# A change to a kernel

A Trainium2 kernel in raw Bass. Each change is traced through the code before it is run; then its result is given, and at the end why.

## The inputs

From the reference program:

~~~python
D_MODEL = 1024
BATCH = 1
SEQ = 256
DEPTH = 2
N_A = DEPTH // 2
N_B = DEPTH - N_A
D_FF = 2816
LRU_WIDTH = D_MODEL
LRU_BLOCKS = 4
LRU_BW = LRU_WIDTH // LRU_BLOCKS
CONV_W = 4
LRU_C = 8.0
N_HEADS = 16
HEAD_DIM = 64
D_ATTN = N_HEADS * HEAD_DIM
Q_BLOCK = 128
EPS = 1e-6
GRID_W = 64
CTX_LEN = 256
FOUR_GROUPS = 4
FOUR_GC = D_MODEL // 8
FOUR_WIDTH = FOUR_GROUPS * FOUR_GC
NA_HEADS = 8
NA_HEAD_DIM = D_MODEL // 16
NA_WIDTH = NA_HEADS * NA_HEAD_DIM
NA_WIN_ROWS = 8
NA_WIN_COLS = 16
POOL_SIZES = (2, 4, 8, 16)
POOL_GC = D_MODEL // len(POOL_SIZES)
MLP_HIDDEN = 4 * D_MODEL
N_MOD = 6
RMS_EPS = 1e-6
N_EVEN = (DEPTH + 1) // 2
N_ODD = DEPTH // 2
_drawn_inputs = setup_inputs
def setup_inputs(seed=0):
    out = dict(first_inputs(seed))
    for name, value in second_inputs(seed + 1).items():
        if name != "x":
            out[name + "_2"] = value
    return out
def setup_inputs(seed=0):
    import zlib
    import numpy as np
    out = dict(_drawn_inputs(seed))
    spreads = {}
    factors = {'ffn1_norm': 8.0,
     'mix_norm': 4.568,
     'a_b_r': 8.0,
     'a_b_i': 8.0,
     'kv_norm': 5.112,
     'k_norm': 8.0,
     'q_norm': 8.0,
     'ffn2_norm': 8.0,
     'norm1_g_2': 7.466,
     'norm2_g_2': 14.7,
     'q_norm_g_2': 24.853,
     'k_norm_g_2': 8.0,
     'rpb_2': 64.0,
     'pool_scale_2': 28.168}
    for name, (base, spread) in spreads.items():
        noise = np.random.default_rng([zlib.crc32(name.encode()), seed]).standard_normal(out[name].shape)
        drawn = base * np.exp(spread * noise) if base else spread * noise
        out[name] = __import__('jax').numpy.asarray(drawn.astype(out[name].dtype))
    for name, factor in factors.items():
        out[name] = (out[name] * factor).astype(out[name].dtype)
    return out
~~~

## The kernel

This version passes the check below. Parts that the changes do not touch are left out, as marked.

~~~python
from contextlib import ExitStack
import numpy as np
from concourse import bass, mybir
F32 = mybir.dt.float32
F32R = mybir.dt.float32r
ALU = mybir.AluOpType
ACT = mybir.ActivationFunctionType
AX_X = mybir.AxisListType.X
P = 128
D = 1024
T = 256
NC = D // P
# ... lines 13 to 17 left out
HD = 64
# ... lines 19 to 21 left out
UNIT = 1024
RING = 8
AHEAD = 6
LAG = 2
GROUPS = [(0, 0), (0, 1), (0, 4), (0, 5), (0, 2), (0, 3), (0, 6), (0, 7), (0, 8), (0, 9), (0, 10), (0, 11)]
# ... lines 27 to 29 left out
CTX_GROUPS = [[0, 1], [4, 5]]
# ... lines 31 to 54 left out
assert UNITS % RING == 0
# ... lines 56 to 73 left out
SPLIT = []
for _c in range(UNITS):
    SPLIT.append((SPLIT[-1] if SPLIT else 0) + (_c not in MOD_UNIT))
# ... lines 77 to 115 left out
class Signals:
    def __init__(self, sem):
# ... lines 118 to 126 left out
        self.hi_ready = sem("hi_ready")
        self.lo_ready = sem("lo_ready")
        self.unit_used = sem("unit_used")
# ... lines 130 to 250 left out
def build(nc, stream, x_in, ctx_in, small, consts, late, poolmat, tab, out):
    with ExitStack() as es:
        def sb(name, cols, dt=F32):
            return es.enter_context(nc.sbuf_tensor(name, [P, cols], dt))
        raw = sb("raw", RING * UNIT)
        w_hi = sb("w_hi", RING * UNIT, F32R)
        w_lo = sb("w_lo", RING * UNIT, F32R)
# ... lines 258 to 273 left out
        u_both, u_hi = u_all[:, :, 0:2 * T], u_all[:, :, T:3 * T]
# ... lines 275 to 310 left out
        def u_lo(k, t0=0, t1=None):
            t1 = t0 + T if t1 is None else t1
            at = 0 if t0 < T else 2 * T
            return u_all[:, k, at + t0:at + t1]
        def half(b):
            return slice(b * 512, (b + 1) * 512)
        def bank2(b):
            return psum[:, b, :].rearrange("p (k t) -> p k t", k=2)
# ... lines 319 to 322 left out
        S = Signals(sem)
        raw_landed = [sem(f"raw_landed{n}") for n in range(RING // 2)]
# ... lines 325 to 327 left out
        def _(sp):
            sp.dma_start(prm[:, :], small).then_inc(S.params_in, 16)
            def load(pair, src, i=0):
                slot = pair % (RING // 2)
                sp.dma_start(raw[:, 2 * slot * UNIT:2 * (slot + 1) * UNIT], src).then_inc(raw_landed[slot], 16)
            for pair in range(RING // 2):
# ... lines 334 to 339 left out
            with sp.Fori(1, UNITS // RING) as i:
                for slot in range(RING // 2):
                    sp.wait_ge(S.lo_ready, RING * i + 2 * slot + 2 - RING)
                    load(slot, stream[i * (RING // 2) + slot])
            sp.wait_ge(S.out_done, 4 * 16)
        @block.gpsimd
        def _(pool):
# ... lines 347 to 364 left out
            def sum_groups(name):
                for g in HOME[name]:
                    l, at = GROUPS[g][0], 4 * GROUPS[g][1]
                    pool.wait_ge(S.lo_ready, last_unit(g) + 1)
                    group_sum(mod_acc[MOD_ACC[g]], S.mod_summed, g + 1, mod[:, l, at:at + 4, 0], S.mod_in, g + 1)
                    for f in range(2):
                        if g == CTX_GROUPS[f][-1]:
                            for n in range(2):
                                at = 4 * GROUPS[CTX_GROUPS[f][n]][1]
                                group_sum(ctx_acc[n], S.ctx_summed, 2 * f + n + 1, mod[:, 0, at:at + 4, 1], S.ctx_mod_in, 2 * f + n + 1)
            pool.wait_ge(S.hi_ready, 4)
# ... lines 376 to 398 left out
        def _(act):
            sc = nc.scalar
            nxt = [0]
            def split_hi(c):
                if c in MOD_UNIT:
                    return
                slot = c % RING
                act.wait_ge(raw_landed[slot // 2], 16 * (c // RING + 1))
                before = [n for n in range(c - RING, -1, -RING) if n not in MOD_UNIT]
                if before:
                    act.wait_ge(S.unit_used, SPLIT[before[0]] + 1)
                u = slice(slot * UNIT, (slot + 1) * UNIT)
                sc.activation(w_hi[:, u], raw[:, u], ACT.Copy).then_inc(S.hi_ready, 1)
# ... lines 412 to 432 left out
            def gain_operand(gain, name, norm=True, early=0, t0=0):
                for b in range(4):
                    x_updated(name, b)
                    for k in (2 * b, 2 * b + 1):
                        sc.activation(u_hi[:, k, t0:t0 + T], x[:, k, :], ACT.Identity, scale=col(gain, k))\
# ... lines 438 to 449 left out
            def normed_operand(n, shift):
                for k in range(NC):
                    act.wait_ge(S.full_ready, NC * n + k + 1)
                    sc.activation(u_hi[:, k, 0:T], ck(buf[3])[:, k, :], ACT.Identity, bias=shift(k))\
                      .then_inc(S.operand_hi, 1)
            def swiglu(name):
# ... lines 456 to 465 left out
                for j in range(FFS - 2):
                    hidden(j, unit_at(name, "down", j) if j >= 2 else 0)
                    pump_to(c0 + RING + j if j < 2 else unit_at(name, "down", j))
# ... lines 469 to 474 left out
            def context_hi(k):
                act.wait_ge(S.ctx_full, k + 1)
                sc.activation(u_hi[:, k, T:2 * T], ck(buf[3])[:, k, :], ACT.Identity, bias=part(0, 0, k, 1))\
                  .then_inc(S.ctx_hi, 1)
            def shift_operand(l):
                sc.activation(u_hi[:, :, T:TS], part(l, 3).unsqueeze(2).broadcast_to([P, NC, 2]), ACT.Copy)\
                  .then_inc(S.shift_hi, 1)
            def mlp_hi(name, gain, b):
                x_updated(name, b)
                for k in (2 * b, 2 * b + 1):
                    sc.activation(u_hi[:, k, 0:T], x[:, k, :], ACT.Identity, scale=ty(gain, k)).then_inc(S.operand_hi, 1)
# ... lines 486 to 488 left out
            def sqrelu(name):
# ... lines 490 to 492 left out
                def pumped(j):
                    return min(unit_at(name, "up", j + 1) + 1 + RING + int(name == "mlp0" and j < MLS - 3), last - 1 - 2 * (j == MLS - 2)) if j + 1 < MLS else last - 1
# ... lines 495 to 507 left out
                for j in range(MLS):
                    hidden(j)
                    if j == 0:
                        pump_to(c0 + RING)
                    elif j == 1:
                        pump_to(c0 + 5 + RING)
                    else:
                        pump_to(pumped(j))
                    if name == "mlp0" and j == 4:
                        sc.activation(u_hi[:, :, TS:TS + 2], part(1, 0).unsqueeze(2).broadcast_to([P, NC, 2]), ACT.Copy)\
                          .then_inc(S.pool_shift_hi, 1)
            def first_hi(b):
                x_updated("start", b)
                for k in (2 * b, 2 * b + 1):
                    sc.activation(u_hi[:, k, 0:T], x[:, k, :], ACT.Identity, scale=col("ffn1_0", k))\
# ... lines 523 to 550 left out
            def xc_hi(b):
                act.wait_ge(S.conv_tap, 2 * (CONV - 1) * (b + 1))
                sc.activation(u_hi[:, 2 * b:2 * b + 2, T:2 * T], xc[:, 2 * b:2 * b + 2, :], ACT.Copy)\
                  .then_inc(S.xc_hi, 1)
            def r_gate(n):
# ... lines 556 to 558 left out
                for k in (2 * n, 2 * n + 1):
                    sc.activation(r[:, k, :], bank2(n)[:, k % 2, :], ACT.Tanh, bias=ty("brh", k), scale=0.5).then_inc(S.r_read, 1)
            def i_gate(n):
                act.wait_ge(S.i_ready, n + 1)
                for k in (2 * n, 2 * n + 1):
                    sc.activation(ig[:, k, :], bank2(n)[:, k % 2, :], ACT.Tanh, bias=ty("bih", k), scale=0.5).then_inc(S.i_read, 1)
# ... lines 565 to 580 left out
            def y_hi(b):
                act.wait_ge(S.lru_y, b + 1)
                sc.activation(u_hi[:, 2 * b:2 * b + 2, 0:T], ck(buf[1])[:, 2 * b:2 * b + 2, :], ACT.Copy)\
# ... lines 584 to 694 left out
            def attended_hi(g):
                act.wait_ge(S.o_ready, g + 1)
                sc.activation(u_hi[:, g, 0:T], psum[:, 5, T:2 * T], ACT.Copy).then_inc(S.operand_hi, 1)
# ... lines 698 to 746 left out
            def four_hi(g):
                act.wait_ge(S.dft3, g + 1)
                sc.activation(u_hi[:, g, 0:T], psum[:, 7, 0:T], ACT.Copy).then_inc(S.operand_hi, 1)
# ... lines 750 to 785 left out
            def na_hi(m):
                act.wait_ge(S.na_o, m + 1)
                sc.activation(u_hi[:, 4 + m, 0:T], bank2(7)[:, m % 2, :], ACT.Copy).then_inc(S.operand_hi, 1)
# ... lines 789 to 838 left out
        def _(dve):
# ... lines 840 to 846 left out
            def split_lo(c):
# ... lines 848 to 850 left out
                dve.wait_ge(S.hi_ready, SPLIT[c])
                u = slice((c % RING) * UNIT, (c % RING + 1) * UNIT)
                ve.tensor_tensor(w_lo[:, u], raw[:, u], w_hi[:, u].bitcast(F32), ALU.subtract).then_inc(S.lo_ready, 1)
# ... lines 854 to 862 left out
            def modulate(c, g, q):
                dve.wait_ge(raw_landed[(c % RING) // 2], 16 * (c // RING + 1))
# ... lines 865 to 874 left out
                w = [raw[:, (c % RING) * UNIT + kk * 512:(c % RING) * UNIT + (kk + 1) * 512] for kk in range(2)]
# ... lines 876 to 913 left out
            def update_x(name, coef=None, banks=range(4)):
                for b in banks:
# ... lines 916 to 919 left out
                    else:
                        for k in (2 * b, 2 * b + 1):
                            ins = ve.scalar_tensor_tensor(x[:, k, :], bank2(b)[:, k % 2, :], coef(k), x[:, k, :],
# ... lines 923 to 984 left out
            def swiglu(name):
                c0, h0 = AT[name], STEPS[name]
                def hidden(j, between=0):
                    dve.wait_ge(S.up_ready, h0 + j + 1)
                    b, both = UP_BANK[j], t2.rearrange("p (k t) -> p k t", k=2)
                    if j < PLAIN:
                        ve.tensor_tensor(both, bank2(b), over2(rstd[:, :]), ALU.mult).then_inc(S.up_scaled, 1)
# ... lines 992 to 1004 left out
                for j in range(FFS - 2):
                    hidden(j, unit_at(name, "down", j) - 1 if j >= 3 else 0)
                    pump_to(c0 + RING + j if j < 2 else unit_at(name, "down", j) - 1)
# ... lines 1008 to 1022 left out
            def add_bias(l, at, end, c=0):
                link(ve.tensor_tensor(mod[:, l, at:end, c], mod[:, l, at:end, c],
                                      prm[:, COL["bmod"] + 48 * l + at:COL["bmod"] + 48 * l + end], ALU.add))
# ... lines 1026 to 1029 left out
            def sqrelu(name):
# ... lines 1031 to 1033 left out
                def pumped(j):
                    return min(unit_at(name, "up", j + 1) + 1 + RING, last - 1 - 2 * (j == MLS - 2)) if j + 1 < MLS else last - 1
                def scaled(j, dst, shift, bank):
                    dve.wait_ge(S.up_ready, h0 + j + 1)
                    ve.tensor_copy(ty(shift, n=2).unsqueeze(2), psum[:, bank:bank + 2, T:T + 1])
                    ve.tensor_tensor(dst.rearrange("p (k t) -> p k t", k=2), psum[:, bank:bank + 2, 0:T],
# ... lines 1040 to 1057 left out
                for j in range(MLS):
                    hidden(j)
                    if j == 0:
                        scaled(2, third, "s_third", 2)
                        pump_to(c0 + RING)
                    elif j == 1:
                        pump_to(c0 + 5 + RING)
# ... lines 1065 to 1094 left out
            for b in range(4):
                acc_ready("rec", b)
                ve.tensor_tensor(pad[:, 2 * b:2 * b + 2, CONV - 1:], bank2(b), over2(rstd[:, :]), ALU.mult)\
                  .then_inc(S.acc_read, 1)
            xc = ck(buf[0])
            def xc_lo(b):
                dve.wait_ge(S.xc_hi, b + 1)
                ve.tensor_tensor(u_lo(slice(2 * b, 2 * b + 2), T), xc[:, 2 * b:2 * b + 2, :],
# ... lines 1103 to 1127 left out
            def read_gate(b):
                acc_ready("gate", b)
                ve.tensor_tensor(ck(buf[1])[:, 2 * b:2 * b + 2, :], bank2(4 + b), over2(rstd[:, :]), ALU.mult)\
# ... lines 1131 to 1142 left out
            def y_lo(b):
                dve.wait_ge(S.operand_hi, NC * OPS["y"] + 2 * b + 2)
                ve.tensor_tensor(u_lo(slice(2 * b, 2 * b + 2)), ck(buf[1])[:, 2 * b:2 * b + 2, :],
# ... lines 1146 to 1274 left out
            def weight_argument(g):
                dve.wait_ge(S.cum_ready, g + 1)
                z = by_head(z_slots[g % 4])
                ve.tensor_tensor(z[:, :, 0:T], z[:, :, 0:T], bank2(4), ALU.subtract)
                ve.tensor_tensor(z[:, :, T:STICK], z[:, :, T:STICK], bank2(5)[:, 0, :].rearrange("p (h c) -> p h c", h=2),
# ... lines 1280 to 1382 left out
            def na_scores(i):
# ... lines 1384 to 1389 left out
                at = (h % 4) * 6 * HD + (2 - 2 * qt) * HD
                t = tabs[h // 4][:, at:at + T]
                bias = bass.AP(t.tensor, t.offset, [t.ap[0], [TABW - at, 2], [1, T]])
                ve.tensor_tensor_reduce(na_slots[i % 4].rearrange("p (k t) -> p k t", k=2), bank2(4 + hh), bias,
# ... lines 1394 to 1400 left out
            def na_lo(m):
                dve.wait_ge(S.operand_hi, NC * OPS["mixed"] + 4 + m + 1)
                ve.tensor_tensor(u_lo(4 + m), bank2(7)[:, m % 2, :], u_hif[:, 4 + m, 0:T],
# ... lines 1404 to 1461 left out
            def scale_z(g):
                dve.wait_ge(S.shift_copied, g // 2 + 1)
                for qt in range(2):
                    ins = ve.scalar_tensor_tensor(ck(buf[3])[:, 2 * g + qt, :], bank2(4 + g)[:, qt, :], tok_scale[:, qt:qt + 1],
# ... lines 1466 to 1492 left out
        def _(pe):
            te = nc.tensor
            def unit_ready(c, i=0):
                pe.wait_ge(S.lo_ready, RING * i + c + 1)
            def operand(name, k):
                pe.wait_ge(S.operand_ready, NC * OPS[name] + k + 1)
            def read(name, b):
                pe.wait_ge(S.acc_read, 4 * RD[name] + b + 1)
            def norm_sum(name):
                n = NRM[name]
                if name in PE_SUMS:
                    for k in range(NC):
                        pe.wait_ge(S.sq_ready, 4 * n + k // 2 + 1)
                        ins = te.matmul(psum[:, NORM_BANK.get(name, 7), 0:T], ones, buf[4][:, k * T:(k + 1) * T], start=k == 0,
                                        stop=k == NC - 1)
                    ins.then_inc(S.ms_psum, 1)
                    return
                if name in POOL_SUMS:
                    pe.wait_ge(S.ctx_ssq, 1)
                else:
                    pe.wait_ge(S.ssq_ready, DVE_SUMS[name] + 1)
                if n == 0:
                    pe.wait_ge(S.consts_in, 16)
                if name == "ctx":
                    pe.wait_ge(S.k_out, 4)
                te.matmul(psum[:, NORM_BANK.get(name, 7), 0:T], ones, buf[4][:, 0:T], start=True, stop=True)\
                  .then_inc(S.ms_psum, 1)
            def product(dst, c, at, hi, lo, first, last, begins=None):
                w = slice((c % RING) * UNIT + at, (c % RING) * UNIT + at + P)
                ins = te.matmul(dst, w_hi[:, w], hi, start=first, stop=False, skip_group_check=True)
                done = int(begun[0] != c) if begins is None else begins
                if done:
                    ins.then_inc(S.unit_used, done)
                    begun[0] = c
                te.matmul(dst, w_hi[:, w], lo, start=False, stop=False, skip_group_check=True)
                return te.matmul(dst, w_lo[:, w], hi, start=False, stop=last, skip_group_check=True)
            begun = [-1]
            def all_k(c, i, dst, w=T):
                unit_ready(c, i)
                for k in range(NC):
                    ins = product(dst, c, k * P, u_hi[:, k, 0:w], u_lo(k) if w == T else m_lo[:, k, 0:w], k == 0, k == NC - 1)
                return ins
            def by_chunk(c, op, dsts, done, w=T, shared=True, between=None):
                unit_ready(c + len(dsts) - 1)
                for k in range(NC):
                    operand(op, k)
                    for s in range(len(dsts)):
                        ins = product(dsts[s], c + s, k * P, u_hi[:, k, 0:w], u_lo(k) if w == T else m_lo[:, k, 0:w],
                                      k == 0 and (s % 2 == 0 or not shared), k == NC - 1,
                                      begins=int(k == (NC - 1 if s else 2 if between else 0)))
                        if k == NC - 1 and s % 2:
                            ins.then_inc(done, 1)
                    if between and k == 1:
                        between()
                begun[0] = c + len(dsts) - 1
            def one_k(c, i, hi, lo, b0, first, last, free=None):
                unit_ready(c, i)
                for n in range(NC):
                    if free and n % 2 == 0:
                        free(n // 2)
                    ins = product(bank2(b0 + n // 2)[:, n % 2, :], c, n * P, hi, lo, first and n % 2 == 0, last)
                    if last and n % 2:
                        ins.then_inc(S.acc_ready, 1)
                return ins
            def project(name, op, b0, free=None, hooks={}, first=0, end=NC, unit0=None):
                for k in range(first, end):
                    operand(op, k)
                    one_k((AT[name] if unit0 is None else unit0) + k - first, 0, u_hi[:, k, 0:T], u_lo(k), b0, k == 0, k == NC - 1,
                          free if k == 0 else None)
                    if k in hooks:
                        hooks[k]()
            def diagonal_block(c, n, b0, t0, done, begins=None):
                if n % 2 == 0:
                    unit_ready(c)
                for kk in range(2):
                    for mo in range(2):
                        k = 2 * n + kk
                        ins = product(bank2(b0 + n)[:, mo, :], c, ((n % 2) * 4 + kk * 2 + mo) * P,
                                      u_hi[:, k, t0:t0 + T], u_lo(k, t0), kk == 0 and mo == 0, kk == 1,
                                      begins=None if begins is None else begins * (kk == 0 and mo == 0))
                ins.then_inc(done, 1)
            def up(c, i, j, bank, h0):
                if not isinstance(j, int) or j > 2:
                    pe.wait_ge(S.up_scaled, h0 + j - 1)
# ... lines 1577 to 1590 stand in the diff
                    pe.wait_ge(S.up_added, a0 + j - PLAIN - 1)
                else:
                    pe.wait_ge(S.up_scaled, h0 + j - 1)
                wide_k(c, i, bank)
                wide_k(c + 1, i, bank + 1).then_inc(S.up_ready, 1)
            def swiglu(name, norm, free=lambda: None):
                c0, h0, a0 = AT[name], STEPS[name], FFN_AT[name] * (FFS - PLAIN)
                def down(j, slot, c, i=0, first=False, last=False):
                    pe.wait_ge(S.hid_ready, h0 + j + 1)
                    one_k(c, i, ff_hi[:, slot, :], ff_lo[:, slot, :], 0, first, last)
                first = [bank2(UP_BANK[j])[:, n, :] for j in range(2) for n in range(2)]
                if name == "ffn0":
                    by_chunk(c0, name, first[:1], S.up_ready)
                    all_k(c0 + 1, 0, first[1]).then_inc(S.up_ready, 1)
                    up(c0 + 2, 0, 1, UP_BANK[1], h0)
                else:
                    by_chunk(c0, name, first, S.up_ready)
                norm_sum(norm)
                free()
                up(unit_at(name, "up", 2), 0, 2, UP_BANK[2], h0)
                up(unit_at(name, "up", 3), 0, 2, UP_BANK[3], h0)
                pe.wait_ge(S.ms_ready, NRM[norm] + 1)
                down(0, 0, unit_at(name, "down", 0), first=True)
                down(1, 1, unit_at(name, "down", 1))
                for j in range(PLAIN, 10):
                    wide_up(unit_at(name, "up", j), 0, j, UP_BANK[j], h0, a0)
                    down(j - 2, (j - 2) % 4, unit_at(name, "down", j - 2))
                with pe.Fori(0, (FFS - 10) // 4) as i:
                    for s in range(4):
                        j, c = 10 + 4 * i + s, unit_at(name, "up", 10 + s)
                        wide_up(c, 2 * i, j, UP_BANK[10 + s], h0, a0)
                        down(j - 2, s, c + 3, 2 * i)
                down(FFS - 2, (FFS - 2) % 4, end_of(name) - 2)
                down(FFS - 1, (FFS - 1) % 4, end_of(name) - 1, last=True)
            def sqrelu(name, norm, between=None):
                c0, h0 = AT[name], STEPS[name]
                def up_pair(j):
                    c, bank = unit_at(name, "up", j), 4 + 2 * (j % 2) if j != 2 else 2
                    if j > 2:
                        pe.wait_ge(S.up_scaled, h0 + max(j - 1, 3))
                    all_k(c, 0, psum[:, bank, 0:TS], w=TS)
                    all_k(c + 1, 0, psum[:, bank + 1, 0:TS], w=TS).then_inc(S.up_ready, 1)
                def down(j, first=False, last=False):
                    c, par = unit_at(name, "down", j), j % 2
                    pe.wait_ge(S.hid_ready, h0 + j + 1)
                    for n in range(2):
                        ins = one_k(c + n, 0, hid_hi[:, par, n * T:(n + 1) * T], hid_lo[:, par, n * T:(n + 1) * T], 0,
                                    first and n == 0, last and n == 1, third_read if first and n == 0 else None)
                    if first:
                        ins.then_inc(S.first_down, 1)
                def third_read(b):
                    if b == 2:
                        pe.wait_ge(S.up_scaled, h0 + 2)
                pe.wait_ge(S.shift_lo, 1 if name == "mlp0" else 2)
                by_chunk(c0, name, [psum[:, 4 + n, 0:TS] for n in range(3)], S.up_ready, TS, False, between)
                norm_sum(norm)
                all_k(c0 + 3, 0, psum[:, 7, 0:TS], w=TS).then_inc(S.up_ready, 1)
                up_pair(2)
                pe.wait_ge(S.ms_ready, NRM[norm] + 1)
                down(0, first=True)
                down(1)
                for j in range(3, MLS):
                    up_pair(j)
                    down(j - 1)
                down(MLS - 1, last=True)
            swiglu("ffn0", "start")
            project("rec", "mix0", 0, lambda b: read("ffn0", b), hooks={1: lambda: norm_sum("ffn0")})
            pe.wait_ge(S.ms_ready, NRM["ffn0"] + 1)
            def gate_chunk(k, done):
                unit_ready(GATE_UNITS[k])
                for n in range(NC):
                    ins = product(bank2(4 + n // 2)[:, n % 2, :], GATE_UNITS[k], n * P, u_hi[:, k, 0:T], u_lo(k),
                                  k == 0 and n % 2 == 0, k == NC - 1, begins=done * (n == 0))
                    if k == NC - 1 and n % 2:
                        ins.then_inc(S.acc_ready, 1)
            def r_block(n, done):
                pe.wait_ge(S.xc_lo, n + 1)
                read("rec", n)
                diagonal_block(R_UNITS[n // 2], n, 0, T, S.r_ready, done)
            def i_block(n, done):
# ... lines 1671 to 1686 left out
            unit_ready(GATE_UNITS[7])
            for n in range(NC):
                for k in (6, 7):
                    ins = product(bank2(4 + n // 2)[:, n % 2, :], GATE_UNITS[k], n * P, u_hi[:, k, 0:T], u_lo(k),
# ... lines 1691 to 1697 left out
            def token_product(dst, c, at, k, tt, first, last, t0=0):
                w, t = slice((c % RING) * UNIT + at, (c % RING) * UNIT + at + 512), slice(t0 + tt * P, t0 + (tt + 1) * P)
                ins = te.matmul(dst, u_hi[:, k, t], w_hi[:, w], start=first, stop=False)
# ... lines 1701 to 1703 left out
                te.matmul(dst, u_hi[:, k, t], w_lo[:, w], start=False, stop=False)
                return te.matmul(dst, u_lo(k, t.start, t.stop), w_hi[:, w], start=False, stop=last)
            def project_tokens(name, b0, free, hooks):
                for k in range(NC):
                    operand("kv", k)
                    unit_ready(AT[name] + k)
# ... lines 1710 to 1717 left out
            def scale_columns():
                pe.wait_ge(S.kv_scale, 1)
                for m, src in enumerate((rstd[:, 0:P], rstd[:, P:T], ms[:, 0:P], ms[:, P:T])):
                    ins = te.matmul(psum[:, 7, KCOL + 2 * m:KCOL + 2 * m + 2], src, ident[:, 0:2], start=m == 0, stop=True,
                                    skip_group_check=True)
                ins.then_inc(S.k_cols, 1)
            def turn_keys():
                for b in range(4):
                    read("k", 2 if b < 2 else 3)
                    for m in range(4):
                        chunk, tt = 2 * b + m // 2, m % 2
                        ins = te.transpose(psum[:, b, m * P:(m + 1) * P], buf[0][:, tt * D + chunk * P:tt * D + (chunk + 1) * P],
# ... lines 1730 to 1736 left out
            def q_unit(u, kks=(0, 1)):
                h, c = u // 4, AT["q"] + u
                unit_ready(c)
# ... lines 1740 to 1745 left out
            def turn_queries(h):
                for b in range(2):
                    pe.wait_ge(S.q_scaled, 2 * h + 2)
                    for m in range(4):
                        chunk, tt = 2 * b + m // 2, m % 2
                        ins = te.transpose(psum[:, 2 * h + b, m * P:(m + 1) * P], q_tok[h][tt][:, chunk * P:(chunk + 1) * P],
# ... lines 1752 to 1758 left out
            for tt in range(2):
                ins = te.matmul(psum[:, 7, KCOL + 2 * tt:KCOL + 2 * tt + 2], eps_ms[:, tt * P:(tt + 1) * P], ident[:, 0:2],
                                start=tt == 0, stop=True, skip_group_check=True)
# ... lines 1762 to 1767 left out
            def scores(g):
# ... lines 1769 to 1771 left out
                for h in range(2):
                    p0 = HD * h
                    te.matmul(psum[:, 6 + h, 0:T], kt_[p0:p0 + HD, g, 0:P], qt_[p0:p0 + HD, g, :], start=True, stop=True)
                for h in range(2):
                    p0 = HD * h
                    ins = te.matmul(psum[:, 6 + h, T:STICK], kt_[p0:p0 + HD, g, P:T], qt_[p0:p0 + HD, g, P:T],
                                    start=True, stop=True)
                ins.then_inc(S.z_ready, 1)
            def sums_after(g):
# ... lines 1781 to 1784 left out
                te.matmul(bank2(4), tri, s[:, :, 0:T], start=True, stop=False, skip_group_check=True)
                te.matmul(bank2(4)[:, :, P:T], ones, s[:, :, T:STICK], start=False, stop=True, skip_group_check=True)
                if g:
                    operand("att", g - 1)
                te.matmul(psum[:, 5, 0:T].rearrange("p (h c) -> p h c", h=2), tri, s[:, :, T:STICK], start=True, stop=True,
                          skip_group_check=True).then_inc(S.cum_ready, 1)
            def attend(g):
                pe.wait_ge(S.w_ready, g + 1)
                for part_, (v0, at, end) in enumerate(((0, 0, T), (D, T, STICK))):
                    for h in range(2):
                        p0, f = HD * h, (2 * g + h) * HD
                        w = z_slots[g % 4][:, h * STICK + at:h * STICK + end]
                        ins = te.matmul(psum[p0:p0 + HD, 5, T + part_ * P:2 * T], buf[2][:, v0 + f:v0 + f + HD], w,
                                        start=part_ == 0, stop=part_ == 1, skip_group_check=True)
                ins.then_inc(S.o_ready, 1)
            def out_products(k, blocks):
                c = AT["wo"] + k
                unit_ready(c)
                for n in blocks:
                    ins = product(bank2(n // 2)[:, n % 2, :], c, n * P, u_hi[:, k, 0:T], u_lo(k),
# ... lines 1805 to 1833 left out
            unit_ready(AT["k2"] + 3)
            for tt in range(2):
                for k in range(NC):
                    at = ((AT["k2"] + k // 2) % RING) * UNIT + (k % 2) * 512
                    w, t, dst = slice(at, at + 512), slice(T + tt * P, T + (tt + 1) * P), psum[:, 4 + tt, :]
                    te.matmul(dst, u_hi[:, k, t], w_hi[:, w], start=k == 0, stop=False)
                    te.matmul(dst, u_hi[:, k, t], w_lo[:, w], start=False, stop=False)
                    ins = te.matmul(dst, u_lo(k, t.start, t.stop), w_hi[:, w], start=False, stop=k == NC - 1)
# ... lines 1842 to 1850 left out
            def turn_keys2():
                read("k2", 3)
                for m in range(4):
                    for j in range(4):
                        at = (j + 2) % 4 * P
                        ins = te.transpose(psum[:, 4 + m, at:at + P], buf[4][:, j * 512 + m * P:j * 512 + (m + 1) * P], ident)
                    ins.then_inc(S.k2_turned, 1)
            def turn_queries2():
                pe.wait_ge(S.q2_scaled, 2)
                pe.wait_ge(S.dft1_out, 4)
                for b in range(2):
                    for m in range(4):
                        chunk, tt = 2 * b + m // 2, m % 2
                        at = 1024 + tt * 512 + chunk * P
                        ins = te.transpose(psum[:, 4 + b, m * P:(m + 1) * P], buf[0][:, at:at + P], ident)
                    ins.then_inc(S.q2_turned, 1)
            dftc = buf5[:, 1024:1024 + 2 * P]
            def token_dft(g):
# ... lines 1869 to 1874 left out
                for qt in range(2):
                    at = qt * 512
                    ins = te.matmul(psum[:, 4 + g % 2, :], buf[4][:, at + g * P:at + (g + 1) * P],
                                    buf5[:, at:at + 512], start=qt == 0, stop=qt == 1)
                ins.then_inc(S.dft1, 1)
            def channel_dft(g):
# ... lines 1881 to 1884 left out
                te.matmul(psum[:, 6, 0:T], dftc[:, 0:P], ab[:, 0:T], start=True, stop=False)
                te.matmul(psum[:, 6, 0:T], dftc[:, P:2 * P], ab[:, T:2 * T], start=False, stop=True)\
                  .then_inc(S.dft2, 1)
            def group_product(g):
# ... lines 1889 to 1892 left out
                unit_ready(c)
# ... lines 1894 to 1896 left out
            def na_scores(p):
# ... lines 1898 to 1902 left out
                for hh in range(2):
                    p0 = HD * hh
                    ins = te.matmul(psum[:, 4 + hh, :], q2[p0:p0 + HD, m, qt * P:(qt + 1) * P], k2[p0:p0 + HD, m, :],
# ... lines 1906 to 1908 left out
            for k in range(NC):
                c = AT["f2"] + k // 2
                if k % 2 == 0:
                    unit_ready(c)
# ... lines 1913 to 1918 left out
            for k in range(NC):
                c = AT["q2"] + k // 2
                if k % 2 == 0:
                    unit_ready(c)
# ... lines 1923 to 1929 left out
            for k in range(NC):
                c = AT["v2"] + k // 2
                if k % 2 == 0:
                    unit_ready(c)
# ... lines 1934 to 1960 left out
            def na_turn(i):
# ... lines 1962 to 1967 left out
                for kt in range(4):
                    ins = te.transpose(psum[:, 6, kt * P:(kt + 1) * P], s[:, kt * P:(kt + 1) * P], ident)
                ins.then_inc(S.na_t, 1)
            def na_attend(m):
# ... lines 1972 to 1974 left out
                for kt in range(4):
                    for hh in range(2):
                        p0, f = HD * hh, (2 * m + hh) * HD
                        w = pt[hh].rearrange("p (k q) -> p k q", k=4)
                        ins = te.matmul(bank2(7)[p0:p0 + HD, m % 2, :], vt[:, kt, f:f + HD], w[:, kt, :],
                                        start=kt == 0, stop=kt == 3, skip_group_check=True)
                ins.then_inc(S.na_o, 1)
            def mix_products(k, blocks):
                operand("mixed", k)
                c = AT["woe"] + k
                unit_ready(c)
                for n in blocks:
# ... lines 1987 to 1991 left out
                    ins = product(bank2(n // 2)[:, n % 2, :], c, n * P, u_hi[:, k, 0:T], u_lo(k),
# ... lines 1993 to 2009 left out
            def pool_block(dst, g, at, hi, lo, first):
                c = AT["pool"] + g // 2
                w = slice((c % RING) * UNIT + ((g % 2) * 4 + at * 2) * P, (c % RING) * UNIT + ((g % 2) * 4 + at * 2 + 2) * P)
                ins = te.matmul(dst, hi, w_hi[:, w], start=first, stop=False, skip_group_check=True)
                te.matmul(dst, lo, w_hi[:, w], start=False, stop=False, skip_group_check=True)
                return ins, te.matmul(dst, hi, w_lo[:, w], start=False, stop=at == 1, skip_group_check=True)
            def pool_channels(g):
                if g % 2 == 0:
                    unit_ready(AT["pool"] + g // 2)
                for kk in range(2):
                    k = 2 * g + kk
                    operand("pool", k)
                    for qt in range(2):
                        t = slice(qt * P, (qt + 1) * P)
                        ins, _ = pool_block(bank2(4 + g)[:, qt, :], g, kk, u_hi[:, k, t], m_lo[:, k, t], kk == 0 and qt == 0)
                        if g == 0 and kk == 0 and qt == 0:
                            ins.then_inc(S.unit_used, 1)
            def pool_shift(g):
                for kk in range(2):
                    k = 2 * g + kk
                    hi, lo = (u[:, k, TS:TS + 1].broadcast_to([P, P]) for u in (u_hi, m_lo))
                    ins, end = pool_block(bank2(2 + g // 2)[:, g % 2, :], g, kk, hi, lo, kk == 0 and g % 2 == 0)
# ... lines 2032 to 2035 left out
            def token_sums():
                pe.wait_ge(S.tok_ssq, 1)
                for qt in range(2):
                    ins = te.matmul(psum[:, 0, 2 * qt:2 * qt + 2], buf[4][:, qt * P:(qt + 1) * P], ones[:, 0:2], start=qt == 0, stop=True,
                                    skip_group_check=True)
                ins.then_inc(S.tok_psum, 1)
            def pool_tokens(g):
# ... lines 2043 to 2046 left out
                for mo in range(2):
                    for qt in range(2):
                        lo, hi = (P - reach, T) if qt else (0, P + reach)
                        ins = te.matmul(bank2(g)[:, mo, lo:hi], ck(buf[3])[:, 2 * g + qt, mo * P:(mo + 1) * P],
                                        buf[2][:, (4 * qt + g) * T + lo:(4 * qt + g) * T + hi],
                                        start=mo == 0 and qt == 0, stop=qt == 1, skip_group_check=True)
# ... lines 2053 to 2066 left out
def weight_stream(w):
    units = np.zeros((UNITS, P, UNIT), np.float32)
# ... lines 2069 to 2072 left out
    def blocks(m):
        return m.reshape(2, 2, 2, P, 2, P).transpose(0, 3, 1, 2, 4, 5).reshape(2, P, UNIT)
    def halves(m):
        return m.reshape(4, 2, P, 512).transpose(0, 2, 1, 3).reshape(4, P, UNIT)
    mods = w["w_mod_2"].reshape(2, 4, 2, P, 12, 4, P).transpose(0, 4, 1, 3, 2, 6, 5).reshape(-1, P, UNIT)
# ... lines 2078 to 2110 left out
    return units.reshape(UNITS // 2, 2, P, UNIT).transpose(0, 2, 1, 3).reshape(UNITS // 2, P, 2 * UNIT)
# ... lines 2112 to 2157 left out
def bias_windows(rpb):
# ... lines 2159 to 2161 left out
    for c in range(64):
        at = 64 + 15 - c
        rows = wide[:, :, at:at + 64]
# ... lines 2165 to 2185 left out
~~~

## The check

Each version is built for the chip and then run in the instruction-level simulator with its race detector on. The run must end, and the outputs must be finite and agree with the reference within bounds. A version can fail by a data race, a semaphore race, a deadlock, NaN or inf, wrong values, a read of memory that it has not written, or a refusal by the build. The simulator fills memory that was never written with NaN and refuses most reads of bytes that still belong to an earlier tile.

## Change 1, to the kernel above

~~~diff
--- before.py
+++ after.py
@@ -1577,14 +1577,18 @@
                 all_k(c, i, bank2(bank)[:, 0, :])
                 all_k(c + 1, i, bank2(bank)[:, 1, :]).then_inc(S.up_ready, 1)
             def wide_k(c, i, bank):
-                unit_ready(c, i)
+                at = (c % RING) * UNIT
+                pe.wait_ge(S.hi_ready, SPLIT[c])
                 for k in range(NC):
-                    w = slice((c % RING) * UNIT + k * P, (c % RING) * UNIT + (k + 1) * P)
-                    ins = te.matmul(bank2(bank), w_hi[:, w], u_both[:, k, :], start=k == 0, stop=False, skip_group_check=True)
+                    ins = te.matmul(bank2(bank), w_hi[:, at + k * P:at + (k + 1) * P], u_both[:, k, :], start=k == 0, stop=False,
+                                    skip_group_check=True)
                     if k == 0:
                         ins.then_inc(S.unit_used, 1)
                         begun[0] = c
-                    ins = te.matmul(bank2(bank)[:, 1, :], w_lo[:, w], u_hi[:, k, 0:T], start=False, stop=k == NC - 1, skip_group_check=True)
+                unit_ready(c, i)
+                for k in range(NC):
+                    ins = te.matmul(bank2(bank)[:, 1, :], w_lo[:, at + k * P:at + (k + 1) * P], u_hi[:, k, 0:T], start=False,
+                                    stop=k == NC - 1, skip_group_check=True)
                 return ins
             def wide_up(c, i, j, bank, h0, a0):
                 if not isinstance(j, int) or j > PLAIN + 1:
~~~

### Trace

1. Hunk list. There is one hunk, all inside `wide_k(c, i, bank)`.
   - The entry wait `unit_ready(c, i)` becomes `pe.wait_ge(S.hi_ready, SPLIT[c])`.
   - The single loop over k, which paired a `w_hi` matmul with a `w_lo` matmul, becomes two loops: eight `w_hi` products, then eight `w_lo` products.
   - `unit_ready(c, i)` moves between the two loops.
   - The weight slice is now written from `at`; ring slot and columns are unchanged.
   - Touched: `w_hi`, `w_lo`, `u_both`, `u_hi`, the PSUM bank `bank`, and semaphores `hi_ready`, `lo_ready`, `unit_used`.

2. Accumulation in the bank. Does the new order upset the PSUM group? The first `w_hi` matmul has `start=True` over `bank2(bank)`, 512 fp32 columns, which is the whole bank. The other seven `w_hi` products add. The eight `w_lo` products then add onto `bank2(bank)[:, 1, :]`, where the bits are already set. The Trainium skill's PSUM page says a matmul without the first flag adds where the bit is set. It also says matmuls complete in program order. The sum has the same terms, and `stop` still falls on the last `w_lo` product. This closes.

3. Ring release. Does `unit_used` still mean that the previous unit is finished? It is incremented by the k == 0 matmul of c, after every product of the preceding unit. `split_hi` waits for `SPLIT[before[0]] + 1`, meaning the unit after the old one has begun. With `w_lo` read last, the next unit's first product still follows it. Reuse of a slot is therefore still held back correctly.

4. Static steps. `wide_up(unit_at(name, "up", j), 0, j, ...)` for j from `PLAIN` to 9 passes i = 0, and c is the true unit. `split_hi` increments `hi_ready` once per unit outside `MOD_UNIT`. `SPLIT[c]` counts those units up to and including c. The wait therefore covers the `w_hi` write of c, and `unit_ready(c, 0)` covers `w_lo`. This part is sound.

5. Looped steps. `with pe.Fori(0, (FFS - 10) // 4) as i` calls `wide_up(c, 2 * i, j, ...)` with c fixed at `unit_at(name, "up", 10 + s)`. `unit_ready(c, 2*i)` waits for `lo_ready` at 8·2i + c + 1, so trip i consumes unit c + 16i. The new wait has no i. D_FF = 2816 at 128 per step suggests 22 steps, hence three trips, i = 0, 1, 2, though the definition of `FFS` is left out.
   - Trip 0: `SPLIT[c]` is right.
   - Trip 1: unit c + 16 is read from the same slot, but the wait is still `SPLIT[c]`, already met in trip 0.
   - Trip 2: the same, with unit c + 32.

6. Does another wait order the `w_hi` write of unit c + 16? Let c be the unit of s = 0. Four steps use 16 units, and `down(j - 2, s, c + 3, 2 * i)` takes the fourth unit of each step, so step s = 3 starts at c + 12. The last wait of trip 0 is then `lo_ready >= c + 16`, which covers units through c + 15. That says DVE finished c + 15, and through `hi_ready` that ACT finished c + 15. It says nothing about c + 16, the next unit ACT splits.

7. The second call in a step, `wide_k(c + 1, i, bank + 1)`, follows `unit_ready(c, i)` from the first call. That covers c + 16 but not c + 17, and its own `hi_ready` wait is equally stale. The same gap opens again.

8. Could the `up_added` wait in `wide_up` carry the order? It waits for `a0 + j - PLAIN - 1`, an increment from DVE's `hidden`. DVE's pump argument there is `unit_at(name, "down", j) - 1`, but whether that pump comes before or after the `up_added` increment is in left-out lines. In `swiglu`, `hidden(j, ...)` takes it as `between`, inside the step. The `hid_ready` wait in `down` concerns step j − 2, and its place relative to those splits is also left out. No printed line places `split_hi(c + 16)` before the PE read.

9. The accesses concerned: ACT runs `sc.activation(w_hi[:, u], raw[:, u], ACT.Copy)` on slot (c + 16) % 8 = c % 8, and PE reads `w_hi[:, at + k * P:...]` on those bytes. ACT's write waits for the old occupant's release, but PE's read does not wait for ACT's increment. The architecture page of the Trainium skill says engines run in parallel and synchronise only through semaphores. The read and the write are thus unordered, and PE may also multiply by the weights of unit c + 8.

10. `w_lo` remains guarded by `unit_ready(c, i)` with its i, so the gap is confined to `w_hi`. No new operand form appears, and no wait became unreachable, so neither refusal nor deadlock follows.

11. Weighing. The static steps and the PSUM order hold. The loop-invariant `hi_ready` threshold leaves the `w_hi` reads unordered from the second trip of the first `swiglu` onward. Wrong values could follow, but the race detector should meet the unordered pair first. The remaining doubt is the hidden order inside DVE's `hidden`. Forecast: a data race on `w_hi` between ACT and PE.

Verdict before the run: it fails with a data race (chance of passing: 5 in 100).

### Result

The version failed with a data race.

~~~text
RaceCondition: Single-core race (core 0)
READ(w_hi) without proper synchronization with prior op WRITE(w_hi) which is Activation instruction #90, but this READ is only synchronized with Activation instructions through #88.
Prior Instruction I-477 : ACT Activation wait:S[unit_used]>=36 out=[dt.float32r@w_hi_set:[[8192, 128], [1, 1024]]] in=[dt.float32@raw_set:[[8192, 128], [1, 1024]], 0, 1, 0] func=ActivationFunctionType.Copy  update:S[hi_ready]++1
Current Instruction I-7208 :  PE Matmult wait:S[hi_ready]>=29 out=[dt.float32@psum_set+2048:[[4096, 128], [1, 512]]] in=[dt.float32r@u_set:[[8192, 128], [1, 512]], dt.float32r@w_hi_set:[[8192, 128], [1, 128]]] start_tensor_calc=True stop_tensor_calc=False tile_size=(128, 128) tile_position=(0, 0)  update:S[unit_used]++1
~~~

## Trying a fix

Steps 5, 6 and 9 found it: PE I-7208 waits for `hi_ready>=29` on every trip. ACT #90, I-477, needs `unit_used>=36`; six split units per ring make it 41, or 29 + 12 on trip 1. Repair: advance `SPLIT[c]` with `i`, for both `wide_k` calls.

~~~diff
--- before.py
+++ after.py
@@ -1579,5 +1579,5 @@
             def wide_k(c, i, bank):
                 at = (c % RING) * UNIT
-                pe.wait_ge(S.hi_ready, SPLIT[c])
+                pe.wait_ge(S.hi_ready, (SPLIT[c + RING] - SPLIT[c]) * i + SPLIT[c])
                 for k in range(NC):
                     ins = te.matmul(bank2(bank), w_hi[:, at + k * P:at + (k + 1) * P], u_both[:, k, :], start=k == 0, stop=False,
~~~

Static calls keep `SPLIT[c]`, since i is 0. In the loop each ring adds the same count of split units, `SPLIT[c + RING] - SPLIT[c]`, likely six, so trip 1 waits for 41 and trip 2 for 53. ACT's writes of those units then precede PE's reads. The risk is an uneven number of `MOD_UNIT` entries over the looped rings, whose layout is left out. The regular stride and the unused unit c + 2 speak against it. ACT depends only on units already begun, so no deadlock is expected. Chance of passing: 90 in 100.

The patched version passed the check.

The pass confirms that the threshold, raised with `i`, orders the `w_hi` reads on every trip simulated; the patched version was not run on a chip. It cures the fault and keeps the split between `w_hi` and `w_lo` products. That every looped ring has six split units rests on left-out lines. The message bears it out for one ring only: a write that waits for 36 reuses the slot of the unit with count 35, which is 29 + 6. "ACT depends only on units already begun" is false: `split_hi` also waits for `raw_landed`, hence for the load.

## Why change 1 failed

A wait orders only the increments that its threshold counts. `hi_ready` never falls, so a threshold without the loop index, once met, holds nothing back on later trips.

Before the change, the entry wait `unit_ready(c, i)` contained `RING * i`, and `split_lo` itself waits for `hi_ready` before it raises `lo_ready`, so both writes were covered.

A chip could be harmed too: the Trainium skill's architecture page says engines synchronize only through semaphores, so PE may read old weights (not run).

The trace in hindsight. The forecast was right. Step 5 decided it: "the wait is still `SPLIT[c]`" on later trips while the unit moves by 16; step 6 showed that the preceding `lo_ready` wait stops at c + 15. Both hold. Step 5 inferred `FFS` as 22, with its definition left out, and step 8 left open the order inside DVE's `hidden`, whose lines are partly left out. The message settles that doubt: PE's knowledge of ACT ends at #88, so no hidden wait orders the pair. The second gap, the `c + 1` call in step 7, goes through the same line, so the indexed wait of the patched version covers it as well.

To carry over. Where a runtime loop waits on a semaphore that only rises, check that the threshold advances per trip by the number of increments that semaphore really gets, here 12 of `hi_ready` against 16 of `lo_ready`, unless another wait already orders the access.
